# A change to a kernel

A Trainium2 kernel in Tile for eight cores. Each change is traced through the code before it is run; then its result is given, and at the end why.

## The inputs

From the reference program:

~~~python
D_MODEL = 1024
BATCH = 1
SEQ = 1024
DEPTH = 1
N_NSA_HEADS = 8
N_KV_HEADS = 2
GQA_GROUP = N_NSA_HEADS // N_KV_HEADS
HEAD_DIM = 64
NSA_WIDTH = N_NSA_HEADS * HEAD_DIM
KV_WIDTH = N_KV_HEADS * HEAD_DIM
N_BRANCHES = 3
N_GATES = N_BRANCHES * N_NSA_HEADS
CMP_BLOCK = 32
CMP_STRIDE = 16
CMP_HIDDEN = 4 * HEAD_DIM
SLC_BLOCK = 64
SLC_TOPK = 16
N_LOCAL_BLOCKS = 2
WINDOW = 512
Q_BLOCK = 128
GMLP_WIDTH = D_MODEL - NSA_WIDTH
N_GMLP_GROUPS = 8
GMLP_GROUP_DIM = GMLP_WIDTH // N_GMLP_GROUPS
GMLP_CHUNK = 128
IN_WIDTH = NSA_WIDTH + 6 * KV_WIDTH + N_GATES + 2 * GMLP_WIDTH
D_FF = ((8 * D_MODEL + 3 * 256 - 1) // (3 * 256)) * 256
N_BUCKETS = 32
REL_MAX_DISTANCE = 128
RMS_EPS = 1e-6
LN_EPS = 1e-5
kernel_name = "nsa_gmlp_parallel_hybrid"
gather_blocks = jax.vmap(jax.vmap(lambda blocks, ix: blocks[ix]))
_drawn_inputs = setup_float32
def setup_float32(seed: int = 0) -> dict:
    key = jax.random.key(0)
    ks = jax.random.split(key, 20)
    f32 = jnp.float32
    L = DEPTH
    def nrm(k, shape, scale):
        return jax.random.normal(k, shape, f32) * scale
    def gain(k, shape):
        return 1.0 + 0.05 * jax.random.normal(k, shape, f32)
    return {
        "x": nrm(ks[0], (BATCH, SEQ, D_MODEL), 1.0),
        "rel_bias": nrm(ks[1], (N_BUCKETS, N_NSA_HEADS), 0.5),
        "norm_mix_pre": gain(ks[2], (L, D_MODEL)),
        "norm_mix_post": gain(ks[3], (L, D_MODEL)),
        "norm_ffn_pre": gain(ks[4], (L, D_MODEL)),
        "norm_ffn_post": gain(ks[5], (L, D_MODEL)),
        "w_in": nrm(ks[6], (L, D_MODEL, IN_WIDTH), D_MODEL ** -0.5),
        "cmp_pos_k": nrm(ks[7], (L, CMP_BLOCK, HEAD_DIM), 0.1),
        "cmp_w1_k": nrm(ks[8], (L, CMP_BLOCK * HEAD_DIM, CMP_HIDDEN), (CMP_BLOCK * HEAD_DIM) ** -0.5),
        "cmp_w2_k": nrm(ks[9], (L, CMP_HIDDEN, HEAD_DIM), CMP_HIDDEN ** -0.5),
        "cmp_pos_v": nrm(ks[10], (L, CMP_BLOCK, HEAD_DIM), 0.1),
        "cmp_w1_v": nrm(ks[11], (L, CMP_BLOCK * HEAD_DIM, CMP_HIDDEN), (CMP_BLOCK * HEAD_DIM) ** -0.5),
        "cmp_w2_v": nrm(ks[12], (L, CMP_HIDDEN, HEAD_DIM), CMP_HIDDEN ** -0.5),
        "gmlp_ln_g": gain(ks[13], (L, GMLP_WIDTH)),
        "gmlp_ln_b": nrm(ks[14], (L, GMLP_WIDTH), 0.02),
        "gmlp_w_s": nrm(ks[15], (L, N_GMLP_GROUPS, GMLP_CHUNK, GMLP_CHUNK), GMLP_CHUNK ** -0.5),
        "gmlp_b_s": gain(ks[16], (L, N_GMLP_GROUPS, GMLP_CHUNK)),
        "w_out": nrm(ks[17], (L, D_MODEL, D_MODEL), D_MODEL ** -0.5),
        "w_gate_up": nrm(ks[18], (L, D_MODEL, 2 * D_FF), D_MODEL ** -0.5),
        "w_down": nrm(ks[19], (L, D_FF, D_MODEL), D_FF ** -0.5),
    }
def setup_float32(seed=0):
    import zlib
    import numpy as np
    out = dict(_drawn_inputs(seed))
    spreads = {}
    factors = {'cmp_pos_k': 8.0, 'gmlp_ln_b': 6.888}
    for name, (base, spread) in spreads.items():
        noise = np.random.default_rng([zlib.crc32(name.encode()), seed]).standard_normal(out[name].shape)
        drawn = base * np.exp(spread * noise) if base else spread * noise
        out[name] = jnp.asarray(drawn.astype(out[name].dtype))
    for name, factor in factors.items():
        out[name] = (out[name] * factor).astype(out[name].dtype)
    return out
def setup_inputs():
    return {k: jnp.asarray(v).astype(jnp.bfloat16) for k, v in setup_float32(0).items()}
~~~

## The kernel

This version passes the check below.

~~~python
import math
import numpy as np
import ml_dtypes
import concourse.bass as bass
from concourse import mybir
ACT = mybir.ActivationFunctionType
OP = mybir.AluOpType
AX = mybir.AxisListType
BF = mybir.dt.bfloat16
F32 = mybir.dt.float32
PSUM = bass.MemoryType.PSUM
DRAM = bass.MemoryType.DRAM
ALL = [list(range(8))]
NEG = -1e30
def input_shard_spec():
    return {
        "x": (None, ("core_a", "core_b", "hbm"), None),
        "rel_bias": (None, ("core_a", "core_b", "hbm")),
    }
def _bucket(d):
    n = np.maximum(d, 0)
    nf = np.maximum(n, 16).astype(np.float32)
    large = 16 + (np.log(nf / np.float32(16)) / np.float32(math.log(8.0)) * np.float32(16)).astype(np.int32)
    return np.where(n < 16, n, np.minimum(large, 31))
def _consts():
    eye = np.eye(128, dtype=np.float32)
    anti63 = np.zeros((128, 64), np.float32)
    for p in range(63):
        anti63[p, 62 - p] = 1
    oh = np.zeros((128, 128), np.float32)
    b = _bucket(np.arange(128))
    for n in range(128):
        oh[b[n], n] += 1
        oh[31, n] -= 1
    oh[32] = 1
    ohr = oh[:, ::-1]
    misc = np.concatenate([eye, eye[:, ::-1], anti63, oh, ohr], 1).astype(ml_dtypes.bfloat16)
    e8 = np.zeros((8, 512), np.float32)
    for g in range(8):
        e8[g, g * 64:(g + 1) * 64] = 1
    return misc, e8.astype(ml_dtypes.bfloat16)
def kernel(tc, ins, outs):
    nc = tc.nc
    out = outs[0]
    V, S, G, T, SY = nc.vector, nc.scalar, nc.gpsimd, nc.tensor, nc.sync
    x_d = ins["x"][0]
    w_in = ins["w_in"][0]
    c_misc, c_e8 = _consts()
    misc_d = nc.inline_tensor(c_misc, "c_misc")
    e8_d = nc.inline_tensor(c_e8, "c_e8")
    with tc.sbuf_pool(name="sb", bufs=1) as P, tc.psum_pool(name="ps", bufs=2) as Q, \
            tc.tile_pool(name="dr", bufs=1, space=DRAM) as D, tc.manual_schedule():
        def sb(name, shape, dt=BF, **kw):
            return P.tile(shape, dt, name=name, **kw)
        def psA(dt=F32):
            return Q.tile([128, 1024], F32, name="psA", tag="A", bufs=2)
        def psB(shape=(128, 512), dt=F32, tag="B"):
            return Q.tile(list(shape), dt, name="ps" + tag, tag=tag, bufs=2)
        def mm(o, l, r, start=True, stop=True):
            return T.matmul(o, l, r, start=start, stop=stop)
        def load(dst, src, after=None, eng=SY):
            d = eng.dma_start(dst, src)
            if after is not None:
                tc.add_manual_dep(d.ins, after.ins.name,
                                  mybir.DependencyInfo(mybir.DependencyClass.Sync, mybir.DependencyReason.DATA),
                                  reason="bulk load behind an exchange")
            return d
        xt = sb("xt", [128, 1024])
        load(xt[:], x_d)
        misc = sb("misc", [128, 576])
        load(misc[:], misc_d[:], eng=S)
        nc.scalar.preload_act_table(ACT.Exp)
        ident, anti, anti63 = misc[:, 0:128], misc[:, 128:256], misc[0:63, 256:319]
        oh, ohr = misc[0:33, 320:448], misc[0:33, 448:576]
        tab = sb("tab", [32, 1])
        gp = sb("gp", [16, 128])
        load(gp[0:8, :], ins["norm_mix_pre"][0].rearrange("(k p) -> k p", p=128))
        load(gp[8:16, :], ins["norm_ffn_pre"][0].rearrange("(k p) -> k p", p=128))
        load(tab[:], ins["rel_bias"][:, :], eng=S)
        wA = sb("wA", [128, 8, 1304], tag="wA")
        wB = sb("wB", [128, 8, 1024], tag="wB")
        w_in3 = w_in.rearrange("(k p) c -> p k c", p=128)
        load(wA[:, :, 0:512], w_in3[:, :, 0:512])
        load(wA[:, :, 768:1304], w_in3[:, :, 768:1304])
        load(wA[:, :, 512:768], w_in3[:, :, 512:768])
        load(wB[:, :, 512:1024], w_in3[:, :, 1816:2328])
        warm = sb("warm", [128, 128])
        V.memset(warm[:], 0.0)
        mhalf = sb("mhalf", [128, 1], F32)
        G.memset(mhalf[:], -0.5)
        tl = sb("tl", [33, 20])
        G.memset(tl[:], 0.0)
        G.memset(tl[32:33, 0:8], NEG)
        G.memset(tl[32:33, 19:20], NEG)
        edge = sb("edge", [128, 128])
        G.memset(edge[:], 0.0)
        G.affine_select(out=edge[:], in_=edge[:], pattern=[[-1, 128]], compare_op=OP.is_gt, fill=NEG, base=0,
                        channel_multiplier=1)
        def spin(n, ps):
            for _ in range(n):
                mm(ps[:, 0:512].rearrange("p (a b) -> p a b", a=4), warm[:], warm[:].unsqueeze(1).to_broadcast([128, 4, 128]))
        wps = psB(tag="V")
        spin(7, wps)
        junk = sb("junk", [128, 1024], tag="junk")
        ss = sb("ss", [128, 2], F32)
        S.activation(junk[:, 0:512], xt[:, 0:512], ACT.Square, accum_out=ss[:, 0:1])
        V.scalar_tensor_tensor(junk[:, 512:1024], xt[:, 512:1024], 1.0, xt[:, 512:1024], OP.mult, OP.mult,
                               accum_out=ss[:, 1:2])
        rs = sb("rs", [128, 1], F32)
        def rstd(dst, s2, eps=1e-6):
            V.scalar_tensor_tensor(dst, s2[:, 0:1], 1024 * eps, s2[:, 1:2], OP.add, OP.add)
            G.tensor_tensor(dst, dst, mhalf[:], OP.pow)
        rstd(rs[:], ss)
        pg = psB((128, 16), BF)
        T.transpose(pg[:], gp[:], ident[0:16, 0:16])
        g8 = sb("g8", [128, 16], F32)
        V.tensor_scalar(g8[:], pg[:], 32.0, None, OP.mult)
        xs = sb("xs", [128, 1024], tag="xs")
        V.tensor_scalar(xs[:], xt[:], rs[:], None, OP.mult)
        spin(3, wps)
        v2 = sb("v2", [128, 8, 134], tag="v2")
        G.memset(v2[:, :, 64:65], 1.0)
        G.memset(v2[:, :, 129:134], 1.0)
        vc = sb("vc", [63, 65])
        G.memset(vc[:, 64:65], 1.0)
        xT = sb("xT", [128, 8, 128], tag="xT")
        def transp(dst, src, gains):
            for h in range(2):
                pt = psB((128, 4, 128), BF, tag="BV"[h])
                for k in range(4):
                    T.transpose(pt[:, k, :], src[:, (h * 4 + k) * 128:(h * 4 + k + 1) * 128], ident)
                if h == 0:
                    V.tensor_tensor(dst[:, 0:4], pt[:], gains[:, 0:4].unsqueeze(2).to_broadcast([128, 4, 128]), OP.mult)
                else:
                    for k in range(4):
                        S.mul(dst[:, 4 + k, :], pt[:, k, :], gains[:, 4 + k:5 + k])
        transp(xT, xs, g8[:, 0:8])
        V.tensor_copy(tl[0:32, 8:9], tab[:])
        V.tensor_copy(tl[0:32, 18:19], tab[:])
        pw = psB(tag="B")
        mm(pw[0:16, 0:128], tl[:, 0:16], oh)
        mm(pw[32:36, 0:128], tl[:, 16:20], ohr)
        wfs = sb("wfs", [36, 128])
        V.tensor_copy(wfs[0:16], pw[0:16, 0:128])
        V.tensor_copy(wfs[32:36], pw[32:36, 0:128])
        wf = D.tile([16, 128], BF, name="wf")
        wr = D.tile([4, 128], BF, name="wr")
        SY.dma_start(wr[:], wfs[32:36])
        SY.dma_start(wf[:], wfs[0:16])
        hk = sb("hk", [128, 2, 128])
        SY.dma_start(hk[:, 0, :], bass.AP(wr.tensor, 256, [[1, 128], [1, 128]]))
        SY.dma_start(hk[:, 1, :], bass.AP(wr.tensor, 128, [[1, 128], [1, 128]]))
        cb = sb("cb", [63, 1024])
        SY.dma_start(cb[:], bass.AP(wf.tensor, 1, [[16, 63], [1, 1024]]))
        posr = sb("posr", [32, 128])
        load(posr[:, 0:64], ins["cmp_pos_k"][0], eng=S)
        load(posr[:, 64:128], ins["cmp_pos_v"][0], eng=S)
        bs = sb("bs", [8, 128])
        load(bs[:], ins["gmlp_b_s"][0], eng=S)
        e8 = sb("e8", [8, 512])
        load(e8[:], e8_d[:], eng=S)
        tq = sb("tq", [128, 8, 128], tag="h1a")
        tk = sb("tk", [128, 8, 128], tag="h1b")
        t2 = sb("t2", [128, 2, 8, 128], tag="t2")
        recQ = sb("recQ", [128, 2, 8, 128])
        recK = sb("recK", [128, 8, 128])
        c2 = sb("c2", [128, 2, 1040])
        rv = sb("rv", [128, 8, 134])
        lo, hi = slice(0, 64), slice(64, 128)
        V.memset(recQ[hi, 0], 0.0)
        V.memset(recQ[lo, 1], 0.0)
        spin(2, wps)
        pq = psA()[:].rearrange("p (t h f) -> p t h f", t=2, h=4)
        for t in range(4):
            for k in range(8):
                mm(pq[:, t // 2, t % 2, :], wA[:, k, t * 128:(t + 1) * 128], xT[:, k, :], k == 0, k == 7)
        tq4 = tq[:].rearrange("p (t e) f -> p t e f", e=2)
        for t in range(2):
            for e, src in enumerate((lo, hi)):
                for dst in (lo, hi):
                    if t == 0:
                        V.tensor_scalar(tq4[dst, 0:2, e, :], pq[src, t, 0:2, :], 0.125, None, OP.mult)
                    else:
                        S.mul(tq4[dst, 2:4, e, :], pq[src, t, 0:2, :], 0.125)
        pk = psB((128, 2, 128), tag="V")
        for t, c in enumerate((768, 1024)):
            for k in range(8):
                mm(pk[:, t, :], wA[:, k, c:c + 128], xT[:, k, :], k == 0, k == 7)
        ck = sb("ck", [128, 2, 128])
        V.tensor_copy(ck[:], pk[:])
        for t, dst in enumerate((lo, hi)):
            for g, src in enumerate((lo, hi)):
                V.tensor_copy(tk[dst, g * 4:g * 4 + 4, :], ck[src, t, :].unsqueeze(1).to_broadcast([64, 4, 128]))
        with tc.collective(replica_groups=ALL, shared_outs=[recQ[:], recK[:], c2[:], rv[:]], sems=3) as cc:
            n0 = 0
            for br, rows in enumerate((lo, hi)):
                n0 += cc.remote_dma_broadcast_einops(recQ[rows, br], tq[rows], remote_sem=cc.sems[0],
                                                     rearrange="R p S f -> S p R f")
            n0 += cc.remote_dma_broadcast_einops(recK[:], tk[:], remote_sem=cc.sems[0], rearrange="R p S f -> S p R f")
            pc = psB((128, 2, 128))
            for t, c in enumerate((512, 640)):
                for k in range(8):
                    mm(pc[:, t, :], wA[:, k, c:c + 128], xT[:, k, :], k == 0, k == 7)
            cv = sb("cv", [128, 2, 128])
            V.tensor_copy(cv[:], pc[:])
            for dst in (lo, hi):
                for g, src in enumerate((lo, hi)):
                    V.tensor_copy(t2[dst, :, g * 4:g * 4 + 4, :], cv[src].unsqueeze(2).to_broadcast([64, 2, 4, 128]))
            pv = psB((128, 2, 256), tag="V")
            for k in range(8):
                mm(pv[:, 0, 0:128], xT[:, k, :], wA[:, k, 896:1024], k == 0, k == 7)
            for k in range(8):
                mm(pv[:, 0, 128:256], xT[:, k, :], wA[:, k, 1152:1280], k == 0, k == 7)
            for k in range(8):
                mm(pv[:, 1, 0:24], xT[:, k, :], wA[:, k, 1280:1304], k == 0, k == 7)
            gt = sb("gt", [128, 24], F32)
            S.activation(gt[:], pv[:, 1, 0:24], ACT.Tanh, scale=0.5)
            for b in range(2):
                dst = v2[:, :, b * 65:b * 65 + 64].rearrange("p (g r) d -> p g r d", g=2)
                src = pv[:, 0, b * 128:(b + 1) * 128].rearrange("p (g d) -> p g d", g=2)
                for g in range(2):
                    S.copy(dst[:, g], src[:, g, :].unsqueeze(1).to_broadcast([128, 4, 64]))
            V.tensor_scalar(v2[:, :, 130:133], gt[:].rearrange("p (h b) -> p h b", b=3), 0.5, 0.5, OP.mult, OP.add)
            n1 = 0
            for half, off in ((lo, 16), (hi, 0)):
                for kv in range(2):
                    n1 += cc.remote_dma_broadcast_einops(
                        c2[half, kv, off:off + 1024].rearrange("p (r f) -> p r f", r=8), t2[half, kv],
                        remote_sem=cc.sems[1], rearrange="R p S f -> S p R f")
            n2 = cc.remote_dma_broadcast_einops(rv[:], v2[:], remote_sem=cc.sems[2], rearrange="R p S f -> S p R f")
            trig_c = cc.last_trigger
            cc.wait_inc(cc.sems[0], n0, acquire=[recQ[:], recK[:]])
            cc.wait_inc(cc.sems[1], n1, acquire=[c2[:]])
            cc.wait_inc(cc.sems[2], n2, acquire=[rv[:]])
        load(wB[:, :, 0:512], w_in3[:, :, 1304:1816], trig_c)
        lng = sb("lng", [128, 2, 512], tag="lng")
        load(lng[:, 0, :], ins["gmlp_ln_g"][0:1, :].partition_broadcast(128), trig_c)
        load(lng[:, 1, :], ins["gmlp_ln_b"][0:1, :].partition_broadcast(128), trig_c)
        w1 = {}
        w2 = {}
        for n in "kv":
            w1[n] = sb("w1" + n, [128, 16, 256], tag="w1" + n)
            src = ins["cmp_w1_" + n][0].rearrange("(b p d) h -> b d p h", b=2, p=16)
            for b in range(2):
                load(w1[n][b * 64:(b + 1) * 64], src[b], trig_c)
            w2[n] = sb("w2" + n, [128, 2, 64])
            load(w2[n][:], ins["cmp_w2_" + n][0].rearrange("(t p) d -> p t d", p=128), trig_c)
        wsr = sb("wsr", [128, 8, 128], tag="wsr")
        load(wsr[:], ins["gmlp_w_s"][0].rearrange("g t s -> t g s"), trig_c)
        wo = sb("wo", [128, 8, 1024], tag="wo")
        load(wo[:], ins["w_out"][0].rearrange("(k p) c -> p k c", p=128), trig_c)
        gpost = sb("gpost", [128, 2, 1024])
        load(gpost[:, 0, :], ins["norm_mix_post"][0:1, :].partition_broadcast(128), trig_c)
        load(gpost[:, 1, :], ins["norm_ffn_post"][0:1, :].partition_broadcast(128), trig_c)
        wgu = ins["w_gate_up"][0].rearrange("(k p) c -> p k c", p=128)
        FW = [512] * 5 + [256]
        wg, wu = [], []
        def load_gu(c, after):
            w = FW[c]
            wt = sb(f"wgu{c}", [128, 2, 8, w], tag=("wgu0", "wgu1", "wgu2", "wgu3", "wB", "w1v")[c])
            load(wt[:, 0], wgu[:, :, c * 512:c * 512 + w], after)
            load(wt[:, 1], wgu[:, :, 2816 + c * 512:2816 + c * 512 + w], after)
            wg.append(wt[:, 0])
            wu.append(wt[:, 1])
        for c in range(3):
            load_gu(c, trig_c)
        pp = psB((64, 64), BF)
        T.transpose(pp[:, 0:32], posr[:, 0:64], ident[0:32, 0:32])
        T.transpose(pp[:, 32:64], posr[:, 64:128], ident[0:32, 0:32])
        pos = sb("pos", [64, 2, 32])
        V.tensor_copy(pos[:], pp[:].rearrange("p (k f) -> p k f", k=2))
        zu = sb("zu", [128, 512], tag="ob1")
        zv = sb("zv", [128, 512], tag="ob0")
        gx = {}
        def gproj_a(c):
            pu = psB(tag="V")
            for k in range(8):
                mm(pu[:], xT[:, k, :], wB[:, k, c - 1304:c - 792], k == 0, k == 7)
            xu = sb(f"xu{c}", [128, 512], tag=f"sg{c > 1304}")
            sq = sb(f"xq{c}", [128, 512], F32, tag="xs")
            S.copy(xu[:], pu[:])
            S.activation(sq[:], pu[:], ACT.Square)
            G.tensor_scalar(sq[:], sq[:], 0.044715, 1.0, OP.mult, OP.add)
            G.tensor_tensor(sq[:], sq[:], xu[:], OP.mult)
            gx[c] = xu, sq
        def gproj_b(c):
            xu, sq = gx[c]
            S.activation(sq[:], sq[:], ACT.Tanh, scale=math.sqrt(2 / math.pi))
            if c == 1304:
                V.scalar_tensor_tensor(zu[:], sq[:], 1.0, xu[:], OP.add, OP.mult)
                return
            V.scalar_tensor_tensor(sq[:], sq[:], 1.0, xu[:], OP.add, OP.mult)
            bst = sb("bst", [128, 6], F32)
            mv = sb("mv", [128, 2], F32)
            lr = sb("lr", [128, 1], F32)
            V.bn_stats(bst[:], sq[:])
            V.bn_aggr(mv[:], bst[:])
            V.tensor_scalar(lr[:], mv[:, 1:2], 4e-5, None, OP.add)
            G.tensor_tensor(lr[:], lr[:], mhalf[:], OP.pow)
            zn = sb("zn", [128, 512], tag="zn")
            V.tensor_scalar(zn[:], sq[:], mv[:, 0:1], lr[:], OP.subtract, OP.mult)
            G.tensor_tensor(zn[:], zn[:], lng[:, 0, :], OP.mult)
            G.tensor_tensor(zv[:], zn[:], lng[:, 1, :], OP.add)
        wsT = sb("wsT", [128, 8, 128])
        mixed = sb("mixed", [128, 1024], tag="h1b")
        mT = sb("mT", [128, 8, 128])
        def spatial_a():
            G.affine_select(out=wsr[:], in_=wsr[:], pattern=[[0, 8], [-1, 128]], compare_op=OP.is_ge, fill=0.0, base=0,
                            channel_multiplier=1)
        def spatial_a2():
            pws = psB((128, 8, 128), BF)
            for g in range(8):
                T.transpose(pws[:, g, :], wsr[:, g, :], ident)
            S.copy(wsT[:], pws[:])
        def spatial_b():
            psv = psB(tag="V")
            for g in range(8):
                sl = slice(g * 64, (g + 1) * 64)
                mm(psv[:, sl], wsT[:, g, :], zv[:, sl], True, False)
                mm(psv[:, sl], bs[:], e8[:, sl], False, True)
            V.scalar_tensor_tensor(mixed[:, 512:1024], psv[:], 0.5, zu[:], OP.mult, OP.mult)
        def spatial_c():
            pm = psB((128, 4, 128), BF, tag="V")
            for k in range(4):
                T.transpose(pm[:, k, :], mixed[:, 512 + k * 128:512 + (k + 1) * 128], ident)
            S.copy(mT[:, 4:8, :], pm[:])
        negm = sb("negm", [128, 3, 8], F32)
        kc = sb("kc", [64, 64])
        osw = sb("osw", [128, 8, 64], F32, tag="lng")
        oc = sb("oc", [128, 8, 64], F32, tag="wsr")
        oall = sb("oall", [128, 8, 64])
        units = [(br, i) for i in (7, 6, 1, 0, 5, 4, 3, 2) for br in range(2)]
        P_, PT_, A_ = {}, {}, {}
        def count(u):
            br, i = u
            return i + 1 if br == 0 else min(i, 4) + 1
        def logits(u):
            br, i = u
            cnt = count(u)
            A = psA()
            near = min(2, cnt)
            def qk(n, start, stop):
                mm(A[:, n * 128:(n + 1) * 128], recQ[:, br, i, :], recK[:, i - n, :], start, stop)
            for n in range(2, cnt):
                cut = br == 1 and n == 4
                qk(n, True, not cut)
            if br == 1 and cnt == 5:
                mm(A[:, 512:640], edge[:], ident, False, True)
            mm(A[:, 0:near * 128], anti, hk[:, 0:near, :].rearrange("p n f -> p (n f)"), True, False)
            for n in range(near):
                qk(n, False, n == near - 1)
            A_[u] = A
        def rowmax(u):
            br, i = u
            V.tensor_reduce(negm[:, br, i:i + 1], A_[u][:, 0:count(u) * 128], AX.X, OP.max, negate=True)
        def expo(u):
            br, i = u
            cnt = count(u)
            P_[u] = sb(f"P{br}", [128, (8, 5)[br], 128], tag=f"P{br}", bufs=2)
            S.activation(P_[u][:, 0:cnt, :], A_[u][:, 0:cnt * 128].rearrange("p (n f) -> p n f", f=128), ACT.Exp,
                         bias=negm[:, br, i:i + 1])
        def flip(u):
            br, i = u
            cnt = count(u)
            tp = psB((128, 8, 128), BF)
            for n in range(cnt):
                T.transpose(tp[:, n, :], P_[u][:, n, :], ident)
            PT_[u] = sb(f"PT{br}", [128, (8, 5)[br], 128], tag=f"PT{br}", bufs=2)
            (S.copy if br == 0 else V.tensor_copy)(PT_[u][:, 0:cnt, :], tp[:, 0:cnt, :])
        av = {}
        def avs(u):
            br, i = u
            if i % 2 and br == 0:
                av[0] = psB((128, 2, 2, 65), tag="V")
            a = av[0]
            cnt = count(u)
            for n in range(cnt):
                mm(a[:, i % 2, br, :], PT_[u][:, n, :], rv[:, i - n, br * 65:br * 65 + 65], n == 0, n == cnt - 1)
            if i % 2 == 0 and br == 1:
                den = sb("den", [128, 2, 2], F32, tag="den", bufs=2)
                V.tensor_scalar(den[:], a[:, :, :, 64], 1e-30, None, OP.max)
                V.reciprocal(den[:], den[:])
                V.tensor_tensor(den[:], den[:], rv[:, i:i + 2, 131:133], OP.mult)
                o = sb("ob", [128, 2, 2, 64], F32, tag="ob", bufs=2)
                V.tensor_tensor(o[:], a[:, :, :, 0:64], den[:].unsqueeze(3).to_broadcast([128, 2, 2, 64]), OP.mult)
                G.tensor_tensor(osw[:, i:i + 2, :], o[:, :, 0, :], o[:, :, 1, :], OP.add)
                if i == 2:
                    for j in (4, 2):
                        G.tensor_tensor(oall[:, j:j + 2, :], osw[:, j:j + 2, :], oc[:, j:j + 2, :], OP.add)
        cx = {}
        def comp_a():
            V.tensor_copy(c2[lo, :, 1024:1040], pos[:, :, 0:16])
            V.tensor_copy(c2[hi, :, 1024:1040], pos[:, :, 16:32])
        def comp_b(kv):
            if kv == 0:
                cx["hp"] = psB((128, 4, 64), tag="V")
            n = "kv"[kv]
            blk = c2[:, kv, 16:1040].rearrange("p (c f) -> p c f", f=16)
            for t in range(2):
                for p in range(16):
                    mm(cx["hp"][:, kv * 2 + t, :], w1[n][:, p, t * 128:(t + 1) * 128], blk[:, :, p], p == 0, p == 15)
        def comp_c():
            hp = cx["hp"]
            hb = sb("hb", [128, 4, 63], F32, tag="junk")
            bias = sb("hbias", [128, 4], F32)
            V.tensor_copy(bias[:], hp[:, :, 63])
            V.tensor_tensor(hb[:], hp[:, :, 0:63], bias[:].unsqueeze(2).to_broadcast([128, 4, 63]), OP.add)
            sq = sb("sq", [128, 4, 63], F32, tag="zn")
            G.tensor_tensor(sq[:], hb[:], hb[:], OP.mult)
            G.tensor_scalar(sq[:], sq[:], 0.044715, 1.0, OP.mult, OP.add)
            G.tensor_tensor(sq[:], sq[:], hb[:], OP.mult)
            cx["hb"], cx["sq"] = hb, sq
        def comp_d():
            hb, sq = cx["hb"], cx["sq"]
            S.activation(sq[:], sq[:], ACT.Tanh, scale=math.sqrt(2 / math.pi))
            hg = sb("hg", [128, 4, 63])
            V.scalar_tensor_tensor(hg[:], sq[:], 1.0, hb[:], OP.add, OP.mult)
            pc = psB((64, 2, 64), tag="V")
            for t in range(2):
                mm(pc[:, 0, 0:63], w2["k"][:, t, :], hg[:, t, :], t == 0, t == 1)
            for t in range(2):
                mm(pc[0:63, 1, :], hg[:, 2 + t, :], w2["v"][:, t, :], t == 0, t == 1)
            V.tensor_scalar(kc[:, 0:63], pc[:, 0, 0:63], 0.5, None, OP.mult)
            V.tensor_scalar(vc[:, 0:64], pc[0:63, 1, :], 0.5, None, OP.mult)
        def cb_a():
            Ac = psB((128, 8, 64), tag="V")
            for i in range(8):
                mm(Ac[:, i, 0:63], recQ[lo, 0, i, :], kc[:, 0:63], True, False)
                mm(Ac[:, i, 0:63], cb[:, i * 128:(i + 1) * 128], anti63, False, True)
            V.tensor_reduce(negm[:, 2, :], Ac[:, :, 0:63], AX.X, OP.max, negate=True)
            V.memset(negm[0:31, 2, 0:1], 0.0)
            lc = sb("lc", [128, 8, 63], F32, tag="junk")
            V.tensor_tensor(lc[:], Ac[:, :, 0:63], negm[:, 2, :].unsqueeze(2).to_broadcast([128, 8, 63]), OP.add)
            cx["Pc"] = sb("Pc", [128, 8, 63], tag="zn")
            S.activation(cx["Pc"][:], lc[:], ACT.Exp)
        def cb_b():
            tp = psB((128, 8, 128), BF)
            for i in range(8):
                T.transpose(tp[0:63, i, :], cx["Pc"][:, i, :], ident)
            cx["PTc"] = sb("PTc", [63, 8, 128], tag="xs")
            S.copy(cx["PTc"][:], tp[0:63])
        def cb_c():
            for g in range(2):
                a = psB((128, 4, 65), tag="V")
                for n in range(4):
                    mm(a[:, n, :], cx["PTc"][:, g * 4 + n, :], vc[:])
                den = sb("denc", [128, 4], F32, tag="denc", bufs=2)
                V.tensor_scalar(den[:], a[:, :, 64], 1e-30, None, OP.max)
                V.reciprocal(den[:], den[:])
                V.tensor_tensor(den[:], den[:], rv[:, g * 4:g * 4 + 4, 130], OP.mult)
                V.tensor_tensor(oc[:, g * 4:g * 4 + 4], a[:, :, 0:64], den[:].unsqueeze(2).to_broadcast([128, 4, 64]),
                                OP.mult)
        def cb_d():
            G.tensor_tensor(oall[:, 6:8, :], osw[:, 6:8, :], oc[:, 6:8, :], OP.add)
            G.tensor_tensor(oall[:, 0:2, :], osw[:, 0:2, :], oc[:, 0:2, :], OP.add)
        fill = {0: [lambda: gproj_a(1816)], 2: [lambda: gproj_b(1816)], 4: [lambda: gproj_a(1304)],
                6: [lambda: gproj_b(1304), comp_a], 7: [lambda: comp_b(0)], 8: [lambda: comp_b(1), comp_c],
                10: [comp_d, spatial_a], 11: [cb_a], 12: [spatial_a2], 13: [cb_b], 14: [cb_c, cb_d], 15: [spatial_b],
                16: [spatial_c]}
        for n in range(len(units) + 3):
            if n < len(units):
                logits(units[n])
                rowmax(units[n])
            if 0 <= n - 2 < len(units):
                flip(units[n - 2])
            if n < len(units):
                expo(units[n])
            if 0 <= n - 3 < len(units):
                avs(units[n - 3])
            for f in fill.get(n, ()):
                f()
        mx3 = mixed[:, 0:512].rearrange("p (r d) -> p r d", r=8)
        with tc.collective(replica_groups=ALL, shared_outs=[mixed[:]], sems=1) as cc:
            (s0,) = cc.sems
            n0 = cc.remote_dma_broadcast_einops(mx3, oall[:], remote_sem=s0, rearrange="R p S f -> S p R f")
            trig_o = cc.last_trigger
            cc.wait_inc(s0, n0, acquire=[mixed[:, 0:512]])
        G.tensor_scalar(gpost[:], gpost[:], 32.0, None, OP.mult)
        for c in range(3, 6):
            load_gu(c, trig_o)
        po = psA()
        def oproj(ks, last):
            for n in range(2):
                for k in ks:
                    mm(po[:, n * 512:(n + 1) * 512], mT[:, k, :], wo[:, k, n * 512:(n + 1) * 512],
                       k == 4, last and k == ks[-1])
        oproj((4, 5, 6, 7), False)
        wps = psB(tag="V")
        spin(4, wps)
        pm = psB((128, 4, 128), BF, tag="V")
        for k in range(4):
            T.transpose(pm[:, k, :], mixed[:, k * 128:(k + 1) * 128], ident)
        S.copy(mT[:, 0:4, :], pm[:])
        oproj((0, 1, 2, 3), True)
        junk = sb("junk2", [128, 1024], tag="junk")
        H = (slice(0, 512), slice(512, 1024))
        def sumsq(src, dst, h):
            S.activation(junk[:, H[h]], src[:, H[h]], ACT.Square, accum_out=dst[:, h:h + 1])
        def postnorm(ps, gain, resid, dst, name, between):
            ssn = sb("ss" + name, [128, 2], F32)
            sumsq(ps, ssn, 0)
            sumsq(ps, ssn, 1)
            rn = sb("rs" + name, [128, 1], F32)
            rstd(rn[:], ssn)
            tmp = sb("tmp" + name, [128, 1024], tag="t2")
            S.mul(tmp[:, H[1]], ps[:, H[1]], rn[:])
            V.scalar_tensor_tensor(tmp[:, H[0]], ps[:, H[0]], rn[:], gain[:, H[0]], OP.mult, OP.mult)
            V.tensor_tensor(dst[:, H[0]], tmp[:, H[0]], resid[:, H[0]], OP.add)
            between(0)
            V.tensor_tensor(tmp[:, H[1]], tmp[:, H[1]], gain[:, H[1]], OP.mult)
            V.tensor_tensor(dst[:, H[1]], tmp[:, H[1]], resid[:, H[1]], OP.add)
            between(1)
        h1 = sb("h1", [128, 1024], tag="h1a")
        ss3 = sb("ss3", [128, 2], F32)
        postnorm(po, gpost[:, 0, :], xt, h1, "2", lambda h: sumsq(h1, ss3, h))
        spin(8, wps2 := psB(tag="V"))
        rs3 = sb("rs3", [128, 1], F32)
        rstd(rs3[:], ss3)
        nc.scalar.preload_act_table(ACT.Silu)
        hs = sb("hs", [128, 1024], tag="xs")
        for h in range(2):
            V.tensor_scalar(hs[:, H[h]], h1[:, H[h]], rs3[:], None, OP.mult)
        hT = sb("hT", [128, 8, 128], tag="xT")
        transp(hT, hs, g8[:, 8:16])
        spin(2, wps2)
        wdt = [sb("wd0", [128, 10, 1024], tag="wA"), sb("wd1", [128, 4, 1024], tag="w1k"),
               sb("wd2", [128, 8, 1024], tag="wo")]
        def wd(t):
            return wdt[0][:, t] if t < 10 else wdt[1][:, t - 10] if t < 14 else wdt[2][:, t - 14]
        for t0, t1_ in ((0, 4), (4, 10), (10, 14), (14, 18), (18, 22)):
            n = 0 if t0 < 10 else 1 if t0 < 14 else 2
            o = (0, 10, 14)[n]
            load(wdt[n][:, t0 - o:t1_ - o],
                 ins["w_down"][0, t0 * 128:t1_ * 128, :].rearrange("(t p) d -> p t d", p=128), trig_o)
        aTs = [sb(f"aT{n}", [128, 8, 128], tag=("P0", "P0", "PT0")[n], bufs=2) for n in range(3)]
        pd = psA()
        for c in range(6):
            nt = 4 if c < 5 else 2
            w = nt * 128
            pg_, pu_ = psB(), psB(tag="V")
            for ps_, ww in ((pg_, wg[c]), (pu_, wu[c])):
                for t in range(nt):
                    for k in range(8):
                        mm(ps_[:, t * 128:(t + 1) * 128], ww[:, k, t * 128:(t + 1) * 128], hT[:, k, :], k == 0, k == 7)
            sg = sb("sg", [128, 512], tag=f"sg{c % 2}")
            S.activation(sg[:, 0:w], pg_[:, 0:w], ACT.Silu)
            V.tensor_tensor(aTs[c // 2][:, c % 2 * 4:c % 2 * 4 + nt, :].rearrange("p t f -> p (t f)"), sg[:, 0:w], pu_[:, 0:w], OP.mult)
        for n in range(2):
            for t in range(22):
                mm(pd[:, n * 512:(n + 1) * 512], aTs[t // 8][:, t % 8, :], wd(t)[:, n * 512:(n + 1) * 512], t == 0, t == 21)
        yo = sb("yo", [128, 1024], tag="wsr")
        postnorm(pd, gpost[:, 1, :], h1, yo, "4", lambda h: None)
        ya = sb("ya", [128, 8, 1024], tag="wgu0")
        with tc.collective(replica_groups=ALL, shared_outs=[ya[:]], sems=1) as cc:
            (s0,) = cc.sems
            n0 = cc.remote_dma_broadcast_einops(ya[:], yo[:], remote_sem=s0, repeat="R p f -> S p R f")
            cc.wait_inc(s0, n0, acquire=[ya[:]])
        SY.dma_start(out[0].rearrange("(r p) f -> p r f", p=128), ya[:])
~~~

## The check

Each version is built for the chip and then run in the instruction-level simulator with its race detector on. The run must end, and the outputs must be finite and agree with the reference within bounds. A version can fail by a data race, a semaphore race, a deadlock, NaN or inf, wrong values, a read of memory that it has not written, or a refusal by the build. The simulator fills memory that was never written with NaN and refuses most reads of bytes that still belong to an earlier tile. Tile gives a tile its slot at its first write; tiles of one tag take their slots in the order in which the code first writes them, while other ready work may be reordered; a deadlock over slots is found when the kernel is built.

## Change 1, to the kernel above

~~~diff
--- before.py
+++ after.py
@@ -80,10 +80,10 @@
         wA = sb("wA", [128, 8, 1304], tag="wA")
         wB = sb("wB", [128, 8, 1024], tag="wB")
         w_in3 = w_in.rearrange("(k p) c -> p k c", p=128)
+        load(wA[:, :, 768:1152], w_in3[:, :, 768:1152])
         load(wA[:, :, 0:512], w_in3[:, :, 0:512])
-        load(wA[:, :, 768:1304], w_in3[:, :, 768:1304])
         load(wA[:, :, 512:768], w_in3[:, :, 512:768])
-        load(wB[:, :, 512:1024], w_in3[:, :, 1816:2328])
+        load(wA[:, :, 1152:1304], w_in3[:, :, 1152:1304])
         warm = sb("warm", [128, 128])
         V.memset(warm[:], 0.0)
         mhalf = sb("mhalf", [128, 1], F32)
@@ -170,18 +170,6 @@
         V.memset(recQ[hi, 0], 0.0)
         V.memset(recQ[lo, 1], 0.0)
         spin(2, wps)
-        pq = psA()[:].rearrange("p (t h f) -> p t h f", t=2, h=4)
-        for t in range(4):
-            for k in range(8):
-                mm(pq[:, t // 2, t % 2, :], wA[:, k, t * 128:(t + 1) * 128], xT[:, k, :], k == 0, k == 7)
-        tq4 = tq[:].rearrange("p (t e) f -> p t e f", e=2)
-        for t in range(2):
-            for e, src in enumerate((lo, hi)):
-                for dst in (lo, hi):
-                    if t == 0:
-                        V.tensor_scalar(tq4[dst, 0:2, e, :], pq[src, t, 0:2, :], 0.125, None, OP.mult)
-                    else:
-                        S.mul(tq4[dst, 2:4, e, :], pq[src, t, 0:2, :], 0.125)
         pk = psB((128, 2, 128), tag="V")
         for t, c in enumerate((768, 1024)):
             for k in range(8):
@@ -191,12 +179,25 @@
         for t, dst in enumerate((lo, hi)):
             for g, src in enumerate((lo, hi)):
                 V.tensor_copy(tk[dst, g * 4:g * 4 + 4, :], ck[src, t, :].unsqueeze(1).to_broadcast([64, 4, 128]))
+        tq4 = tq[:].rearrange("p (t e) f -> p t e f", e=2)
+        for t in range(2):
+            pq = psA()[:, 0:256].rearrange("p (h f) -> p h f", h=2)
+            for h in range(2):
+                for k in range(8):
+                    c = (t * 2 + h) * 128
+                    mm(pq[:, h, :], wA[:, k, c:c + 128], xT[:, k, :], k == 0, k == 7)
+            for e, src in enumerate((lo, hi)):
+                for dst in (lo, hi):
+                    o = tq4[dst, t * 2:t * 2 + 2, e, :]
+                    if t:
+                        S.mul(o, pq[src], 0.125)
+                    else:
+                        V.tensor_scalar(o, pq[src], 0.125, None, OP.mult)
         with tc.collective(replica_groups=ALL, shared_outs=[recQ[:], recK[:], c2[:], rv[:]], sems=3) as cc:
-            n0 = 0
+            n0 = cc.remote_dma_broadcast_einops(recK[:], tk[:], remote_sem=cc.sems[0], rearrange="R p S f -> S p R f")
             for br, rows in enumerate((lo, hi)):
                 n0 += cc.remote_dma_broadcast_einops(recQ[rows, br], tq[rows], remote_sem=cc.sems[0],
                                                      rearrange="R p S f -> S p R f")
-            n0 += cc.remote_dma_broadcast_einops(recK[:], tk[:], remote_sem=cc.sems[0], rearrange="R p S f -> S p R f")
             pc = psB((128, 2, 128))
             for t, c in enumerate((512, 640)):
                 for k in range(8):
@@ -232,6 +233,7 @@
             cc.wait_inc(cc.sems[0], n0, acquire=[recQ[:], recK[:]])
             cc.wait_inc(cc.sems[1], n1, acquire=[c2[:]])
             cc.wait_inc(cc.sems[2], n2, acquire=[rv[:]])
+        load(wB[:, :, 512:1024], w_in3[:, :, 1816:2328], trig_c)
         load(wB[:, :, 0:512], w_in3[:, :, 1304:1816], trig_c)
         lng = sb("lng", [128, 2, 512], tag="lng")
         load(lng[:, 0, :], ins["gmlp_ln_g"][0:1, :].partition_broadcast(128), trig_c)
@@ -277,15 +279,16 @@
             for k in range(8):
                 mm(pu[:], xT[:, k, :], wB[:, k, c - 1304:c - 792], k == 0, k == 7)
             xu = sb(f"xu{c}", [128, 512], tag=f"sg{c > 1304}")
-            sq = sb(f"xq{c}", [128, 512], F32, tag="xs")
+            sq = sb(f"xq{c}", [128, 512], F32, tag="junk" if c == 1304 else "xs")
             S.copy(xu[:], pu[:])
             S.activation(sq[:], pu[:], ACT.Square)
             G.tensor_scalar(sq[:], sq[:], 0.044715, 1.0, OP.mult, OP.add)
             G.tensor_tensor(sq[:], sq[:], xu[:], OP.mult)
             gx[c] = xu, sq
         def gproj_b(c):
+            S.activation(gx[c][1][:], gx[c][1][:], ACT.Tanh, scale=math.sqrt(2 / math.pi))
+        def gproj_c(c):
             xu, sq = gx[c]
-            S.activation(sq[:], sq[:], ACT.Tanh, scale=math.sqrt(2 / math.pi))
             if c == 1304:
                 V.scalar_tensor_tensor(zu[:], sq[:], 1.0, xu[:], OP.add, OP.mult)
                 return
@@ -295,8 +298,12 @@
             lr = sb("lr", [128, 1], F32)
             V.bn_stats(bst[:], sq[:])
             V.bn_aggr(mv[:], bst[:])
-            V.tensor_scalar(lr[:], mv[:, 1:2], 4e-5, None, OP.add)
+            G.tensor_scalar(lr[:], mv[:, 1:2], 4e-5, None, OP.add)
             G.tensor_tensor(lr[:], lr[:], mhalf[:], OP.pow)
+            gx["ln"] = mv, lr
+        def gproj_d():
+            mv, lr = gx["ln"]
+            sq = gx[1816][1]
             zn = sb("zn", [128, 512], tag="zn")
             V.tensor_scalar(zn[:], sq[:], mv[:, 0:1], lr[:], OP.subtract, OP.mult)
             G.tensor_tensor(zn[:], zn[:], lng[:, 0, :], OP.mult)
@@ -326,7 +333,7 @@
             S.copy(mT[:, 4:8, :], pm[:])
         negm = sb("negm", [128, 3, 8], F32)
         kc = sb("kc", [64, 64])
-        osw = sb("osw", [128, 8, 64], F32, tag="lng")
+        osw = sb("osw", [128, 8, 64], F32, tag="h1a")
         oc = sb("oc", [128, 8, 64], F32, tag="wsr")
         oall = sb("oall", [128, 8, 64])
         units = [(br, i) for i in (7, 6, 1, 0, 5, 4, 3, 2) for br in range(2)]
@@ -413,6 +420,8 @@
         def comp_d():
             hb, sq = cx["hb"], cx["sq"]
             S.activation(sq[:], sq[:], ACT.Tanh, scale=math.sqrt(2 / math.pi))
+        def comp_e():
+            hb, sq = cx["hb"], cx["sq"]
             hg = sb("hg", [128, 4, 63])
             V.scalar_tensor_tensor(hg[:], sq[:], 1.0, hb[:], OP.add, OP.mult)
             pc = psB((64, 2, 64), tag="V")
@@ -453,10 +462,10 @@
         def cb_d():
             G.tensor_tensor(oall[:, 6:8, :], osw[:, 6:8, :], oc[:, 6:8, :], OP.add)
             G.tensor_tensor(oall[:, 0:2, :], osw[:, 0:2, :], oc[:, 0:2, :], OP.add)
-        fill = {0: [lambda: gproj_a(1816)], 2: [lambda: gproj_b(1816)], 4: [lambda: gproj_a(1304)],
-                6: [lambda: gproj_b(1304), comp_a], 7: [lambda: comp_b(0)], 8: [lambda: comp_b(1), comp_c],
-                10: [comp_d, spatial_a], 11: [cb_a], 12: [spatial_a2], 13: [cb_b], 14: [cb_c, cb_d], 15: [spatial_b],
-                16: [spatial_c]}
+        fill = {3: [lambda: gproj_a(1816)], 5: [lambda: gproj_b(1816), lambda: gproj_a(1304)],
+                6: [lambda: gproj_c(1816)], 7: [lambda: gproj_b(1304), comp_a], 8: [lambda: gproj_c(1304), gproj_d],
+                9: [lambda: comp_b(0)], 10: [lambda: comp_b(1), comp_c], 12: [comp_d, spatial_a], 13: [comp_e],
+                14: [cb_a], 15: [cb_b, spatial_a2], 16: [cb_c, cb_d, spatial_b], 17: [spatial_c]}
         for n in range(len(units) + 3):
             if n < len(units):
                 logits(units[n])
@@ -478,12 +487,11 @@
         G.tensor_scalar(gpost[:], gpost[:], 32.0, None, OP.mult)
         for c in range(3, 6):
             load_gu(c, trig_o)
-        po = psA()
+        po = [psA(), psA()]
         def oproj(ks, last):
             for n in range(2):
                 for k in ks:
-                    mm(po[:, n * 512:(n + 1) * 512], mT[:, k, :], wo[:, k, n * 512:(n + 1) * 512],
-                       k == 4, last and k == ks[-1])
+                    mm(po[n][:, 0:512], mT[:, k, :], wo[:, k, n * 512:(n + 1) * 512], k == 4, last and k == ks[-1])
         oproj((4, 5, 6, 7), False)
         wps = psB(tag="V")
         spin(4, wps)
@@ -495,31 +503,31 @@
         junk = sb("junk2", [128, 1024], tag="junk")
         H = (slice(0, 512), slice(512, 1024))
         def sumsq(src, dst, h):
-            S.activation(junk[:, H[h]], src[:, H[h]], ACT.Square, accum_out=dst[:, h:h + 1])
+            S.activation(junk[:, H[h]], src, ACT.Square, accum_out=dst[:, h:h + 1])
         def postnorm(ps, gain, resid, dst, name, between):
             ssn = sb("ss" + name, [128, 2], F32)
-            sumsq(ps, ssn, 0)
-            sumsq(ps, ssn, 1)
+            sumsq(ps[0][:, 0:512], ssn, 0)
+            sumsq(ps[1][:, 0:512], ssn, 1)
             rn = sb("rs" + name, [128, 1], F32)
             rstd(rn[:], ssn)
-            tmp = sb("tmp" + name, [128, 1024], tag="t2")
-            S.mul(tmp[:, H[1]], ps[:, H[1]], rn[:])
-            V.scalar_tensor_tensor(tmp[:, H[0]], ps[:, H[0]], rn[:], gain[:, H[0]], OP.mult, OP.mult)
-            V.tensor_tensor(dst[:, H[0]], tmp[:, H[0]], resid[:, H[0]], OP.add)
+            tmp = [sb(f"tmp{name}{h}", [128, 512], tag=("t2", "zn")[h]) for h in range(2)]
+            S.mul(tmp[1][:], ps[1][:, 0:512], rn[:])
+            V.scalar_tensor_tensor(tmp[0][:], ps[0][:, 0:512], rn[:], gain[:, H[0]], OP.mult, OP.mult)
+            V.tensor_tensor(dst[0][:], tmp[0][:], resid[0], OP.add)
             between(0)
-            V.tensor_tensor(tmp[:, H[1]], tmp[:, H[1]], gain[:, H[1]], OP.mult)
-            V.tensor_tensor(dst[:, H[1]], tmp[:, H[1]], resid[:, H[1]], OP.add)
+            V.tensor_tensor(tmp[1][:], tmp[1][:], gain[:, H[1]], OP.mult)
+            V.tensor_tensor(dst[1][:], tmp[1][:], resid[1], OP.add)
             between(1)
-        h1 = sb("h1", [128, 1024], tag="h1a")
+        h1 = [sb("h1_0", [128, 512], tag="h1a"), sb("h1_1", [128, 512], tag="ob1")]
         ss3 = sb("ss3", [128, 2], F32)
-        postnorm(po, gpost[:, 0, :], xt, h1, "2", lambda h: sumsq(h1, ss3, h))
+        postnorm(po, gpost[:, 0, :], [xt[:, h] for h in H], h1, "2", lambda h: sumsq(h1[h][:], ss3, h))
         spin(8, wps2 := psB(tag="V"))
         rs3 = sb("rs3", [128, 1], F32)
         rstd(rs3[:], ss3)
         nc.scalar.preload_act_table(ACT.Silu)
         hs = sb("hs", [128, 1024], tag="xs")
         for h in range(2):
-            V.tensor_scalar(hs[:, H[h]], h1[:, H[h]], rs3[:], None, OP.mult)
+            V.tensor_scalar(hs[:, H[h]], h1[h][:], rs3[:], None, OP.mult)
         hT = sb("hT", [128, 8, 128], tag="xT")
         transp(hT, hs, g8[:, 8:16])
         spin(2, wps2)
@@ -533,7 +541,7 @@
             load(wdt[n][:, t0 - o:t1_ - o],
                  ins["w_down"][0, t0 * 128:t1_ * 128, :].rearrange("(t p) d -> p t d", p=128), trig_o)
         aTs = [sb(f"aT{n}", [128, 8, 128], tag=("P0", "P0", "PT0")[n], bufs=2) for n in range(3)]
-        pd = psA()
+        pd = [psA(), psA()]
         for c in range(6):
             nt = 4 if c < 5 else 2
             w = nt * 128
@@ -547,12 +555,14 @@
             V.tensor_tensor(aTs[c // 2][:, c % 2 * 4:c % 2 * 4 + nt, :].rearrange("p t f -> p (t f)"), sg[:, 0:w], pu_[:, 0:w], OP.mult)
         for n in range(2):
             for t in range(22):
-                mm(pd[:, n * 512:(n + 1) * 512], aTs[t // 8][:, t % 8, :], wd(t)[:, n * 512:(n + 1) * 512], t == 0, t == 21)
-        yo = sb("yo", [128, 1024], tag="wsr")
-        postnorm(pd, gpost[:, 1, :], h1, yo, "4", lambda h: None)
+                mm(pd[n][:, 0:512], aTs[t // 8][:, t % 8, :], wd(t)[:, n * 512:(n + 1) * 512], t == 0, t == 21)
+        yo = [sb("yo0", [128, 512], tag="ob0"), sb("yo1", [128, 512], tag="xs")]
+        postnorm(pd, gpost[:, 1, :], [t[:] for t in h1], yo, "4", lambda h: None)
         ya = sb("ya", [128, 8, 1024], tag="wgu0")
-        with tc.collective(replica_groups=ALL, shared_outs=[ya[:]], sems=1) as cc:
-            (s0,) = cc.sems
-            n0 = cc.remote_dma_broadcast_einops(ya[:], yo[:], remote_sem=s0, repeat="R p f -> S p R f")
-            cc.wait_inc(s0, n0, acquire=[ya[:]])
-        SY.dma_start(out[0].rearrange("(r p) f -> p r f", p=128), ya[:])
+        with tc.collective(replica_groups=ALL, shared_outs=[ya[:]], sems=2) as cc:
+            n0 = [cc.remote_dma_broadcast_einops(ya[:, :, H[h]], yo[h][:], remote_sem=cc.sems[h], repeat="R p f -> S p R f")
+                  for h in range(2)]
+            for h in range(2):
+                cc.wait_inc(cc.sems[h], n0[h], acquire=[ya[:, :, H[h]]])
+        for h in range(2):
+            SY.dma_start(out[0].rearrange("(r p) f -> p r f", p=128)[:, :, H[h]], ya[:, :, H[h]])
~~~

### Trace

1. The diff, hunk by hunk.
 - wA arrives in four column loads; wB 512:1024 moves after the first exchange.
 - pq (PSUM tag A) moves behind pk and tk and becomes two 256-column tiles.
 - recK is sent before recQ on `cc.sems[0]`.
 - `xq1304` takes tag junk. gproj_b is split into b, c and d, and one add moves to GpSimd.
 - osw moves from tag lng to h1a. comp_d is split into d and e. The `fill` table is retimed.
 - po and pd become two A tiles each. tmp, h1 and yo become halves under tags t2/zn, h1a/ob1 and ob0/xs.
 - The last exchange uses two semaphores and two stores.

2. wA coverage. The loads are 768:1152, 0:512, 512:768 and 1152:1304, which tile 0:1304 exactly. The k projection reads 768:896 and 1024:1152, v reads 896:1024 and 1152:1280, and gates read 1280:1304. Every column is written under the same tile. For wB, `gproj_a(1816)` reads `c - 1304` = 512 to 1024, loaded by `load(wB[:, :, 512:1024], w_in3[:, :, 1816:2328], trig_c)`, which is written before the loop. Covered.

3. Is the q projection still the same? Old index t ran 0..3 with columns t*128. Now `c = (t * 2 + h) * 128` gives 0, 128 for t=0 and 256, 384 for t=1. Each pq is [128,2,128] fp32, 1 KiB in one bank. The h=1 start clears that bank's bits, as the Trainium skill's PSUM page says, but the h=0 group has finished its k=7 and its data stays. `tq4[dst, t * 2:t * 2 + 2, e, :]` is [64,2,128], equal to `pq[src]`. VectorE drains t=0 and ScalarE t=1 from separate tiles. Values are identical.

4. Send order: does the count on `cc.sems[0]` still hold? n0 starts with the recK amount and adds two recQ amounts; the wait takes the sum once and acquires both buffers. Only the full total meets the wait, so order among the three is immaterial. tk is complete before its send and tq before its sends.

5. osw on tag h1a. Members in first-write order are tq (2048 B), osw (8*64*4 = 2048 B), h1_0 (1024 B). osw's first write is in avs at index 3, n=6. Could it overwrite tq while the send still reads it? The send names `tq[rows]` as its source, so it is an accessor of the tile, and Tile's release depends on all accessors; the G add waits on it. That send needs nothing from n=6. osw's last read is the oall adds at n=18, before h1_0 is written after the second exchange. Had osw stayed on lng, gproj_d at n=8 would read lng after osw's write at n=6; the move avoids that.

6. Tag junk: junk, xq1304 (n=5), hb (n=10), lc (n=14), junk2. xq1304 is last read by gproj_c(1304) at n=8; hb by comp_e at n=13; lc by the Exp at n=14. Each end precedes the next start. Tag xs: xs, xq1816 (n=3, last read by gproj_d at n=8), PTc (n=15, read n=16), hs, yo1. Also in order. Sizes are at most 2048 B.

7. Tag zn: zn (n=8), sq of comp_c (n=10, last read comp_e n=13), Pc (n=14, read n=15), tmp21, tmp41. Tag ob1: zu (n=8, read in spatial_b n=16), then h1_1. Tag ob0: zv, then yo0. Tag wsr: wsr is read by spatial_a2 at n=15 and oc is first written at n=16. No later tile is needed before an earlier one ends.

8. PSUM tag V, two slots. av tiles live over n=3..6, 7..10, 11..14 and 15..18, taking one slot throughout. The other carries pu (n=3, n=5), hp (n=9..10), pc (n=13), Ac (n=14), a for g=0 then g=1 (n=16), psv (n=16), pm (n=17). Would strict alternation of slots hang a for g=1 behind the av of n=15? Slots come from the free pool, so the freed slot of a for g=0 is taken. At n=14 avs index 11 has already finished its av before Ac. No wait on a later instruction arises.

9. Data order in `fill`. gproj_b(1816) at n=5 runs Tanh on what G multiplied at n=3. gproj_c at n=6 sets mv and lr, gproj_d at n=8 reads `gx["ln"]`. comp_a at n=7 fills c2 1024:1040 before comp_b at n=9 and 10. comp_d is 12, comp_e 13, cb_a 14 (reads kc), cb_b 15, cb_c 16 (reads vc). cb_d at n=16 reads osw 6:8 (n=6) and 0:2 (n=10). At n=18 osw 4:6 dates from n=14 and oc from n=16. The loop runs n=0..18, so key 17 executes. `G.tensor_scalar(lr[:], mv[:, 1:2], ...)` touches only SBUF, legal for GpSimd.

10. po and pd. Four A banks-worth are two 4 KiB slots. po takes both after the last two logits tiles are drained by rowmax and expo. pd takes both after postnorm drains po; the gate and up matmuls use B and V, so nothing blocks. Each half starts at k == 4 or t == 0 in its own bank, and stops at the last k or t=21.

11. postnorm operands. `sumsq` now takes an AP; callers pass `ps[h][:, 0:512]` or `h1[h][:]`. resid is a list of xt slices, then of h1 APs; dst is a list of tiles. All are [128,512] against `gain[:, H[h]]`. h1_0 and h1_1 have no later tag mate, so the second postnorm reads live data. hs reads both halves after they are written.

12. Last exchange. Send h writes `ya[:, :, H[h]]` and raises `cc.sems[h]`; wait h takes `n0[h]` and acquires that half; store h reads only that half. Can one half's increments meet the other's wait? They sit on distinct semaphores, so no. The stores write disjoint output columns. ya follows wgu0 inside a collective that declares the whole tile shared, after all wg[0] reads in this program.

13. Space: lng, h1a, junk, xs, zn, ob0 and ob1 all keep their maximum sizes, so nothing grows.

14. Weighing. No step ended in a fault. The riskiest new access is osw's write at n=6 into tq's slot, soon after the broadcast; the tile release that depends on the send, an accessor of tq, closes it. Second is V-slot pressure at n=16, closed by free-pool allocation. The forecast is that the version passes.

Verdict before the run: it passes the check (chance of passing: 86 in 100).

### Result

The version passed the check.

## Why change 1 passed

A near version deadlocked:

~~~text
concourse.bass_interp.DeadlockException: Deadlock detected!
Tile osw_390 (needed by I-565, InstTensorTensor from kernel.py::393) is waiting for a slot of tag 'lng' of pool 'sb' (bufs=1); all of that tag's slots are held by lng_349.
If the tiles on a line above must be live at the same time, raise bufs= for their tag or give some of them another tag.
Core 0, ins I-572, InstTensorScalarPtr from kernel.py::301 deadlocked waiting for instruction I-565, InstTensorTensor from kernel.py::393 to start in instruction I-572
Core 0, ins I-573, InstTensorTensor from kernel.py::302 deadlocked waiting for instruction I-572, InstTensorScalarPtr from kernel.py::301 to complete in instruction I-573
[cut]
~~~

From that version to this one:

~~~diff
--- before.py
+++ after.py
@@ -334,5 +334,5 @@
         negm = sb("negm", [128, 3, 8], F32)
         kc = sb("kc", [64, 64])
-        osw = sb("osw", [128, 8, 64], F32, tag="lng")
+        osw = sb("osw", [128, 8, 64], F32, tag="h1a")
         oc = sb("oc", [128, 8, 64], F32, tag="wsr")
         oall = sb("oall", [128, 8, 64])
~~~

The place most likely to break is `osw`. Change 1 splits LayerNorm: `gproj_d`, which reads `lng[:, 0, :]` and `lng[:, 1, :]`, now sits at `fill` key 8, while `avs` first writes `osw` at n=6 (units index 3, br 1, i 6).

With `tag="lng"` and one buffer, `osw` needs the slot `lng` holds until `gproj_d` has run. The near version shows that: `Tile osw_390` waits for tag 'lng', "held by lng_349", and I-572 and I-573, from lines 301 and 302, the two GpSimd instructions of `gproj_c` that make `lr`, wait behind I-565, the G add into `osw`. I-572 comes after I-565 on GpSimd and waits for it to start; I-565 cannot start before `lng` is released by the reads in `gproj_d`, which are GpSimd instructions still later in program order, on a `zn` that needs that `lr`. The cycle is over program order.

`tag="h1a"` breaks it. That slot's earlier tile is `tq`, whose readers are the broadcasts issued before the loop; nothing in them needs n=6. The next tile of the tag, `h1_0`, is written after the second exchange, past the last reads of `osw`. In the kernel before the change, `gproj_b(1816)` at key 2 read `lng` before n=6, so `tag="lng"` was safe there.

On a chip. No chip run of this version is shown, and a pass in the simulator leaves that open.

The trace in hindsight. The forecast was right. Step 5 decided it: it placed the first write of `osw` at n=6, the reads of `lng` at n=8, and named the move off `lng` as what avoids the clash, though as overwriting; with one buffer the run shows a slot deadlock instead. False: step 5's "gproj_d at n=8 would read lng after osw's write at n=6" — that write never starts. Step 10's "Four A banks-worth are two 4 KiB slots" is true: tag A has two 4 KiB slots, which are four 2 KiB banks, and each `po` half uses one bank of its own slot. Step 8 rested on free-pool reuse, which the pass bears out for this build.

To carry over. When a change delays the last read of a tile in a one-buffer tag, check that the next tile of that tag is first written after that read in program order; otherwise, where that read waits behind the write, the build finds a slot deadlock.
